# Rebalancing of the output-weight parking, residual parking and paired output products: engines, delays, PSUM banks, statistics and stores

A Trainium2 kernel in Tile, reviewed for correctness before it was run.

## The reference

~~~python
import math
import jax, jax.numpy as jnp
from jax import lax
import numpy as np
D_MODEL = 1024
BATCH = 1
SEQ = 1024
DEPTH = 1
DEC_BATCH = 1
DEC_SEQ = 1024
PAST_LEN = 128
N_MEM = 256
DA_HEADS = 4
DA_DH = D_MODEL // 16
DA_DV = 2 * DA_DH
DA_W = DA_HEADS * DA_DV
CV_W = D_MODEL // 4
CONV_K = 3
MX_HEADS = 4
MX_DH = D_MODEL // 16
MX_W = MX_HEADS * MX_DH
MIX_W = DA_W + CV_W + MX_W
QK_W = 2 * DA_HEADS * DA_DH
SPLITS = (QK_W, QK_W, DA_W, DA_W, CV_W, CV_W, CV_W, CV_W, MX_W, MX_W)
IN_W = sum(SPLITS)
ROPE_THETA = 500000.0
ROT_DIM = DA_DH // 4
Q_BLOCK = 128
ALPHA = (2 * DEPTH) ** 0.25
BETA = (8 * DEPTH) ** -0.25
LN_EPS = 1e-5
kernel_name = "hybrid_diffattn_shortconv_memxattn_encoder"
def layer_norm(x, g, b):
    x32 = x.astype(jnp.float32)
    mu = jnp.mean(x32, axis=-1, keepdims=True)
    var = jnp.mean(jnp.square(x32 - mu), axis=-1, keepdims=True)
    y = (x32 - mu) * lax.rsqrt(var + LN_EPS) * g.astype(jnp.float32) + b.astype(jnp.float32)
    return y.astype(x.dtype)
def rms_norm(x, g):
    x32 = x.astype(jnp.float32)
    y = x32 * lax.rsqrt(jnp.mean(jnp.square(x32), axis=-1, keepdims=True) + LN_EPS) * g.astype(jnp.float32)
    return y
def rope_tables(seq_len):
    inv_freq = ROPE_THETA ** (-jnp.arange(0, ROT_DIM, 2, dtype=jnp.float32) / ROT_DIM)
    ang = jnp.arange(seq_len, dtype=jnp.float32)[:, None] * inv_freq[None, :]
    return jnp.cos(ang), jnp.sin(ang)
def partial_rope(x, cos, sin):
    xr = x[..., :ROT_DIM].astype(jnp.float32)
    xp = x[..., ROT_DIM:]
    half = ROT_DIM // 2
    x1, x2 = xr[..., :half], xr[..., half:]
    c = cos[None, :, None, None, :]
    s = sin[None, :, None, None, :]
    rot = jnp.concatenate([x1 * c - x2 * s, x2 * c + x1 * s], axis=-1).astype(x.dtype)
    return jnp.concatenate([rot, xp], axis=-1)
def diff_attention(q, k, v, lam, lam_init, subln_g):
    B, S = q.shape[0], q.shape[1]
    nb = S // Q_BLOCK
    scale = DA_DH ** -0.5
    qb = jnp.moveaxis(q.reshape(B, nb, Q_BLOCK, DA_HEADS, 2, DA_DH), 1, 0)
    def block(qblk):
        s = jnp.einsum('bqhcd,bkhcd->bhcqk', qblk, k).astype(jnp.float32) * scale
        p = jax.nn.softmax(s, axis=-1)
        a = p[:, :, 0] - lam * p[:, :, 1]
        return jnp.einsum('bhqk,bkhd->bqhd', a.astype(v.dtype), v)
    o = lax.map(block, qb)
    o = jnp.moveaxis(o, 0, 1).reshape(B, S, DA_HEADS, DA_DV)
    o = rms_norm(o, subln_g) * (1.0 - lam_init)
    return o.reshape(B, S, DA_W).astype(v.dtype)
def short_conv(u, w):
    C = u.shape[-1]
    return lax.conv_general_dilated(
        u, w[:, None, :].astype(u.dtype), window_strides=(1,),
        padding=((CONV_K // 2, CONV_K // 2),),
        dimension_numbers=('NWC', 'WIO', 'NWC'), feature_group_count=C)
def memory_attention(q, mem, w_mem_kv):
    B, S = q.shape[0], q.shape[1]
    kv = mem @ w_mem_kv
    k, v = jnp.split(kv, 2, axis=-1)
    qh = q.reshape(B, S, MX_HEADS, MX_DH)
    kh = k.reshape(B, N_MEM, MX_HEADS, MX_DH)
    vh = v.reshape(B, N_MEM, MX_HEADS, MX_DH)
    s = jnp.einsum('bqhd,bkhd->bhqk', qh, kh).astype(jnp.float32) * (MX_DH ** -0.5)
    p = jax.nn.softmax(s, axis=-1).astype(v.dtype)
    o = jnp.einsum('bhqk,bkhd->bqhd', p, vh)
    return o.reshape(B, S, MX_W)
def encoder_layer(x, mem, w_in, w_mem_kv, lam_q1, lam_k1, lam_q2, lam_k2, subln_g,
                  conv_w, w_o, ln_g, ln_b, cos, sin, layer_idx):
    B, S, _ = x.shape
    proj = x @ w_in
    idx = []
    acc = 0
    for w in SPLITS[:-1]:
        acc += w
        idx.append(acc)
    q_da, k_da, v_da, g_da, b_cv, c_cv, h_cv, g_cv, q_mx, g_mx = jnp.split(proj, idx, axis=-1)
    lam_init = 0.8 - 0.6 * math.exp(-0.3 * layer_idx)
    lam = (jnp.exp(jnp.sum(lam_q1.astype(jnp.float32) * lam_k1.astype(jnp.float32)))
           - jnp.exp(jnp.sum(lam_q2.astype(jnp.float32) * lam_k2.astype(jnp.float32))) + lam_init)
    q = partial_rope(q_da.reshape(B, S, DA_HEADS, 2, DA_DH), cos, sin)
    k = partial_rope(k_da.reshape(B, S, DA_HEADS, 2, DA_DH), cos, sin)
    v = v_da.reshape(B, S, DA_HEADS, DA_DV)
    o_da = diff_attention(q, k, v, lam, lam_init, subln_g) * jax.nn.silu(g_da)
    o_cv = b_cv * short_conv(c_cv * h_cv, conv_w) * jax.nn.silu(g_cv)
    o_mx = memory_attention(q_mx, mem, w_mem_kv) * jax.nn.silu(g_mx)
    out = jnp.concatenate([o_da, o_cv, o_mx], axis=-1) @ w_o
    return layer_norm(ALPHA * x + out, ln_g, ln_b)
def trunk(x, mem, in_ln_g, in_ln_b, w_in, w_mem_kv, lam_q1, lam_k1, lam_q2, lam_k2,
          subln_g, conv_w, w_o, ln_g, ln_b):
    cos, sin = rope_tables(x.shape[1])
    h = layer_norm(x, in_ln_g, in_ln_b)
    for l in range(DEPTH):
        h = encoder_layer(h, mem, w_in[l], w_mem_kv[l], lam_q1[l], lam_k1[l], lam_q2[l], lam_k2[l],
                          subln_g[l], conv_w[l], w_o[l], ln_g[l], ln_b[l], cos, sin, l)
    return h
def setup_inputs(seed: int = 0) -> dict:
    key = jax.random.key(seed)
    ks = jax.random.split(key, 17)
    f32 = jnp.float32
    v_start = 2 * QK_W
    col_scale = jnp.ones((IN_W,), f32).at[v_start:v_start + DA_W].set(BETA)
    w_in = jax.random.normal(ks[4], (DEPTH, D_MODEL, IN_W), f32) * (D_MODEL ** -0.5) * col_scale
    kv_scale = jnp.ones((2 * MX_W,), f32).at[MX_W:].set(BETA)
    w_mem_kv = jax.random.normal(ks[5], (DEPTH, D_MODEL, 2 * MX_W), f32) * (D_MODEL ** -0.5) * kv_scale
    return {
        "x_prompt": jax.random.normal(ks[0], (BATCH, SEQ, D_MODEL), f32),
        "x_sample": jax.random.normal(ks[1], (DEC_BATCH, DEC_SEQ, D_MODEL), f32),
        "mem_prompt": jax.random.normal(ks[2], (BATCH, N_MEM, D_MODEL), f32),
        "mem_sample": jax.random.normal(ks[3], (DEC_BATCH, N_MEM, D_MODEL), f32),
        "in_ln_g": 1.0 + 0.02 * jax.random.normal(ks[6], (D_MODEL,), f32),
        "in_ln_b": 0.02 * jax.random.normal(ks[7], (D_MODEL,), f32),
        "w_in": w_in,
        "w_mem_kv": w_mem_kv,
        "lam_q1": 0.1 * jax.random.normal(ks[8], (DEPTH, DA_DH), f32),
        "lam_k1": 0.1 * jax.random.normal(ks[9], (DEPTH, DA_DH), f32),
        "lam_q2": 0.1 * jax.random.normal(ks[10], (DEPTH, DA_DH), f32),
        "lam_k2": 0.1 * jax.random.normal(ks[11], (DEPTH, DA_DH), f32),
        "subln_g": 1.0 + 0.02 * jax.random.normal(ks[12], (DEPTH, DA_DV), f32),
        "conv_w": jax.random.normal(ks[13], (DEPTH, CONV_K, CV_W), f32) * (CONV_K ** -0.5),
        "w_o": jax.random.normal(ks[14], (DEPTH, MIX_W, D_MODEL), f32) * (MIX_W ** -0.5) * BETA,
        "ln_g": 1.0 + 0.02 * jax.random.normal(ks[15], (DEPTH, D_MODEL), f32),
        "ln_b": 0.02 * jax.random.normal(ks[16], (DEPTH, D_MODEL), f32),
    }
def reference(x_prompt, x_sample, mem_prompt, mem_sample, in_ln_g, in_ln_b, w_in, w_mem_kv,
              lam_q1, lam_k1, lam_q2, lam_k2, subln_g, conv_w, w_o, ln_g, ln_b):
    y_prompt = trunk(x_prompt, mem_prompt, in_ln_g, in_ln_b, w_in, w_mem_kv, lam_q1, lam_k1,
                     lam_q2, lam_k2, subln_g, conv_w, w_o, ln_g, ln_b)
    y_sample = trunk(x_sample, mem_sample, in_ln_g, in_ln_b, w_in, w_mem_kv, lam_q1, lam_k1,
                     lam_q2, lam_k2, subln_g, conv_w, w_o, ln_g, ln_b)
    return (y_prompt, y_sample)
_first_inputs = setup_inputs
def setup_inputs(seed=0):
    import zlib
    import numpy as np
    out = dict(_first_inputs(seed))
    spreads = {}
    factors = {'mem_prompt': 6.467,
     'mem_sample': 6.359,
     'w_mem_kv': 5.586,
     'lam_q1': 3.358,
     'lam_k1': 8.0,
     'lam_q2': 8.0,
     'subln_g': 8.0,
     'ln_g': 2.857,
     'ln_b': 2.858}
    for name, (base, spread) in spreads.items():
        noise = np.random.default_rng([zlib.crc32(name.encode()), seed]).standard_normal(out[name].shape)
        drawn = base * np.exp(spread * noise) if base else spread * noise
        out[name] = __import__('jax').numpy.asarray(drawn.astype(out[name].dtype))
    for name, factor in factors.items():
        out[name] = (out[name] * factor).astype(out[name].dtype)
    return out
_narrow_inputs = setup_inputs
def setup_inputs(seed=0):
    out = dict(_narrow_inputs(seed))
    wider = {'lam_k1': 3.49,
     'lam_q2': 12.0,
     'lam_k2': 3.03,
     'subln_g': 8.72,
     'ln_g': 3.21,
     'ln_b': 3.21}
    for name, times in wider.items():
        mean = out[name].mean()
        out[name] = (mean + times * (out[name] - mean)).astype(out[name].dtype)
    return out
_drawn_inputs = setup_inputs
def setup_inputs(seed=0):
    import zlib
    import numpy as np
    out = dict(_drawn_inputs(seed))
    spreads = {}
    factors = {}
    for name, (base, spread) in spreads.items():
        noise = np.random.default_rng([zlib.crc32(name.encode()), seed]).standard_normal(out[name].shape)
        drawn = base * np.exp(spread * noise) if base else spread * noise
        out[name] = __import__('jax').numpy.asarray(drawn.astype(out[name].dtype))
    for name, factor in factors.items():
        out[name] = (out[name] * factor).astype(out[name].dtype)
    return out
~~~

## The kernel before

This version passed the check below.

Parts that the change does not touch are left out, as marked.

~~~python
import heapq
import math
from contextlib import ExitStack
import numpy as np
import concourse.bass as bass
import concourse.tile as tile
from concourse import mybir
from concourse.masks import make_identity
from concourse._compat import with_exitstack
F32 = mybir.dt.float32
F32R = mybir.dt.float32r
AF = mybir.ActivationFunctionType
ALU = mybir.AluOpType
AX = mybir.AxisListType
PSUM = bass.MemoryType.PSUM
DRAM = bass.MemoryType.DRAM
P = 128
D = 1024
S = 1024
HS = 512
KB = D // P
H = 4
DH = 64
NMEM = 256
ROT = 16
THETA = 500000.0
ALPHA = 2.0 ** 0.25
EPS = 1e-5
LAM_INIT = 0.8 - 0.6 * math.exp(0.0)
QSCALE = DH ** -0.5
Q0, K0, V0, G0 = 0, 512, 1024, 1536
CB, CC, CH, CG = 2048, 2304, 2560, 2816
QM, GM = 3072, 3328
MKV = 3584
X1, X2, X3 = 3000, 4200, 6200
PD = 1000
TX = (8600, 10600, 14400, 16400, 20500, 22500, 26500, 28500)
TN, TM = 2300, 4500
N0, N1 = 19700, 34000
P2 = 2000
WS = 2500, 5000
W0, W1 = 2500, 1500
LAG = 2200
FD = 800
RD = 2500
MD = 800
XB = 2600
RP = 162000
WP, WP1 = 4500, 9000
PARK, PGAP = (0, 3, 6, 9, 12, 16), 12000
GD = 3500
WD = 2600
SETS = (("Q", 4), ("K", 4), ("V", 4), ("G", 4), ("CB", 2), ("CC", 2), ("CH", 2), ("CG", 2),
        ("QM", 2), ("GM", 2), ("MK", 2), ("MV", 2))
TILE = {}
# ... lines 56 to 58 left out
NT = len(TILE)
SWAP = list(range(8, 16)) + list(range(8)) + list(range(16, 32))
MEMORDER = (0, 2, 1, 3)
# ... lines 62 to 92 left out
def encoder(ctx, tc, x0, x1, xt1, memt, wt, wo, cols, lam4, rope, ln_rows, y0, y1):
    nc = tc.nc
    X, Y = (x0, x1), (y0, y1)
# ... lines 96 to 98 left out
    pool = ctx.enter_context(tc.tile_pool(name="sb", bufs=1))
    dram = ctx.enter_context(tc.tile_pool(name="dr", bufs=1, space=DRAM))
    psS = ctx.enter_context(tc.tile_pool(name="psS", bufs=2, space=PSUM))
    psF = ctx.enter_context(tc.tile_pool(name="psF", bufs=1, space=PSUM))
    psX = ctx.enter_context(tc.tile_pool(name="psX", bufs=1, space=PSUM))
    psO = ctx.enter_context(tc.tile_pool(name="psO", bufs=1, space=PSUM))
    BUFS = dict(wraw=2, wh=2, wl=2, kh=2, kl=2, qh=3, ql=3, vh=2, vl=2, e0=8, ev=5, gt=2, og=2, r0=4, small=16)
    def sb(shape, dt, tag, name):
        return pool.tile(shape, dt, tag=tag, name=name, bufs=BUFS.get(tag, 1))
    def bank(shape, name):
        return psX.tile(shape, F32, tag="x", name=name)
    dma = nc.sync.dma_start
    V, G, A, T = nc.vector, nc.gpsimd, nc.scalar, nc.tensor
    def hi_of(out, x, scale=1.0):
        G.tensor_scalar(out, x, scale, 1.0, op0=ALU.mult, op1=ALU.mult)
    def lo_of(out, x, hi, eng=None):
        (eng or V).tensor_tensor(out, x, hi.bitcast(F32), op=ALU.subtract)
    def flat(t, offset, ap):
        return bass.AP(tensor=t.tensor, offset=t.offset + offset, ap=ap)
    const = {}
    def constants():
        ident = const["ident"] = pool.tile([P, P], F32, name="ident")
        make_identity(nc, ident)
        ones = const["ones"] = pool.tile([P, 1], F32, name="ones")
        G.memset(ones, 1.0)
        mhalf = const["mhalf"] = pool.tile([P, 8], F32, name="mhalf")
        G.memset(mhalf, -0.5)
        ccol = const["ccol"] = pool.tile([P, 32], F32, name="ccol")
# ... lines 127 to 130 left out
    def small_constants():
        ccol, lamt = const["ccol"], const["lamt"]
        gain = const["gain"] = pool.tile([P, 1], F32, name="gain")
        V.tensor_scalar(gain, ccol[:, 22:23], 0.5 * (1.0 - LAM_INIT), None, op0=ALU.mult)
        cwh = const["cwh"] = pool.tile([P, 2, 3], F32, name="cwh")
        V.tensor_scalar(cwh, ccol[:, 16:22].rearrange("p (j k) -> p j k", j=2), 0.5, None, op0=ALU.mult)
        lpr = sb([P, 2, DH], F32, "sq", "lpr")
        V.tensor_tensor(lpr[:, 0], lamt[:, 0], lamt[:, 1], op=ALU.mult)
        V.tensor_tensor(lpr[:, 1], lamt[:, 2], lamt[:, 3], op=ALU.mult)
        ls = pool.tile([P, 2], F32, name="ls")
        V.reduce_sum(ls, lpr, axis=AX.X)
        le = pool.tile([P, 2], F32, name="le")
        lam = pool.tile([P, 1], F32, name="lam")
        lamneg = const["lamneg"] = pool.tile([P, 1], F32, name="lamneg")
        def close():
            V.tensor_scalar(lam, le[:, 0:1], le[:, 1:2], LAM_INIT, op0=ALU.subtract, op1=ALU.add)
            V.tensor_scalar(lamneg, lam, -1.0, None, op0=ALU.mult)
        after(3000, lambda: A.activation(le, ls, AF.Exp))
        after(6000, close)
    def dt_(shape, name):
        return dram.tile(shape, F32, name=name)
# ... lines 152 to 158 left out
    wt_d = dt_([4, 4, 2, P, HS], "wot")
    r_d = [dt_([S, D], f"res{g}") for g in range(2)]
    h_d = [dt_([KB, 2, P, HS], f"h{i}") for i in range(2)]
    stats = [pool.tile([P, 2, 8], F32, name=f"st{g}") for g in range(2)]
# ... lines 163 to 167 left out
    def row_stats(g, t, xt):
        st = stats[g]
        bs = sb([P, 2, 6], F32, "small", "bs")
        for j in range(2):
            V.bn_stats(bs[:, j, :], xt[:, j * HS:(j + 1) * HS])
        mv = sb([P, 2], F32, "small", "mv")
        V.bn_aggr(mv, bs)
        nm = sb([P, 2], F32, "small", "nm")
        V.tensor_scalar(nm[:, 0:1], mv[:, 0:1], -1.0, None, op0=ALU.mult)
        V.tensor_scalar(nm[:, 1:2], mv[:, 1:2], EPS, None, op0=ALU.add)
        def finish():
            G.tensor_tensor(st[:, 1, t:t + 1], nm[:, 1:2], const["mhalf"][:, 0:1], op=ALU.pow)
# ... lines 180 to 188 left out
    def norm_transpose(half, kb):
        gcol, bcol = const["ccol"][:, 0:8], const["ccol"][:, 8:16]
        pt = psS.tile([P, S], F32, tag="s", name="pt")[:, 0:HS]
# ... lines 192 to 198 left out
    def keep_stats():
        def turn():
            pw = bank([16, P], "pst")
            T.transpose(pw, stats[1].rearrange("p i t -> p (i t)"), const["ident"])
            rw = sb([16, P], F32, "ev", "strw")
# ... lines 204 to 215 left out
    def park_rows(half, kb):
# ... lines 217 to 229 left out
        def close():
            G.tensor_tensor(x, x, shift, op=ALU.add)
            hi = sb([P, HS], F32R, tag, "hhi")
            hi_of(hi, x)
            def low():
                V.tensor_tensor(x, x, hi.bitcast(F32), op=ALU.subtract)
                after(2000, lambda: dma(h_d[half][kb, 0], hi.bitcast(F32)))
                after(2000, lambda: dma(h_d[half][kb, 1], x))
# ... lines 238 to 249 left out
    def weights_load(key, c=slice(0, D)):
# ... lines 251 to 265 left out
        dma(raws[key][:, c], wt[TILE[key]][:, c])
    def weights_split(key, eng=None, parts=1):
        if key not in split:
            weights_load(key)
        if key not in split:
# ... lines 271 to 274 left out
            if parts > 1:
                for i, c in enumerate(halves):
                    if key[1] and i == 0:
                        A.activation(wh[:, c], raw[:, c], AF.Copy)
                    else:
                        hi_of(wh[:, c], raw[:, c])
                    lo_of(wl[:, c], raw[:, c], wh[:, c], V if key[1] and i == 0 else G)
            elif fillers.i < n_first:
                A.activation(wh, raw, AF.Copy) if fillers.i < 4 else hi_of(wh, raw)
                for c, e in zip(halves, (V, G)):
                    lo_of(wl[:, c], raw[:, c], wh[:, c], e)
            else:
                hi_of(wh, raw)
                if eng is V:
                    after(1500, lambda: lo_of(wl, raw, wh, V))
                else:
                    lo_of(wl, raw, wh, G)
            split[key] = wh, wl
            if fillers.i >= n_first - 5:
                pd = dt_([2, P, D], f"w{TILE[key]}")
                def park():
                    for d, t in zip(pd, (wh, wl)):
                        dma(d, t.bitcast(F32))
                    parked[key] = pd
                after(WP1 if fillers.i < n_first else WP, park)
    class Fillers:
        def __init__(self, items):
            self.items = items
            self.i = self.k = self.bank = 0
            self.tiles = [(it[0], it[1]) if it[0] not in ("do", "out", "pair") else None for it in items]
        def done(self):
            return self.i >= len(self.items)
        def deep(self):
            return until[7] <= self.i < until[9]
        def ahead(self, i):
            out = []
            for key in self.tiles[i:]:
                if key is not None and (not out or out[-1] != key):
                    out.append(key)
                if len(out) == 3:
                    break
            return out
        def step(self):
            while not self.done() and self.items[self.i][0] == "do":
                self.items[self.i][1]()
                self.i += 1
# ... lines 321 to 356 left out
            if self.k == 1:
                if self.i == 3:
                    after(2600, lambda key=self.keys[1]: weights_split(key))
                elif len(self.keys) > 1:
                    weights_split(self.keys[1], None if self.tiles[self.i] == self.tiles[self.i - 1] or self.i < n_first else V)
                if len(self.keys) > 2 and (self.keys[2] not in parked or self.deep()):
                    load = lambda key=self.keys[2]: weights_load(key)
                    load() if self.i < n_first else after(WD, load)
# ... lines 365 to 370 left out
        def next_bank(self, name):
            self.bank ^= 1
            return psF.tile([P, HS], F32, tag=f"f{self.bank}", name=name)
        def left(self):
            return sum(KB for it in self.items[self.i:] if it[0] != "do") - self.k
    def store(dst, src, ns=1500):
        after(ns, lambda: dma(dst, src))
    QT, KT = {}, {}
    def rotated(ps, half, scale, outs):
# ... lines 380 to 385 left out
        def join():
            G.tensor_tensor(sw, sw, r[:, 1, c], op=ALU.mult)
            G.tensor_tensor(t, t, sw, op=ALU.add)
            after(RD, lambda: A.activation(hi, t, AF.Copy, scale=scale))
            after(RD + 1000, lambda: V.scalar_tensor_tensor(
                lo, t, scale, hi.bitcast(F32), op0=ALU.mult, op1=ALU.subtract))
        after(1500, join)
    def evac_q(ps, j, g, half):
# ... lines 394 to 400 left out
    def evac_v(ps, j, g, half):
# ... lines 402 to 406 left out
        def turn():
            pt = bank([P, 4, P], "pvt")
            for i in range(4):
                T.transpose(pt[:, i, :], s[:, i * P:(i + 1) * P], const["ident"])
# ... lines 411 to 416 left out
    def silu2(out, ps):
        th = sb([P, HS], F32, "ev", "tanh")
        A.activation(th, ps, AF.Tanh, scale=0.5)
        V.scalar_tensor_tensor(out, th, 1.0, ps, op0=ALU.add, op1=ALU.mult)
    def evac_gate(dst):
        def go(ps, j, g, half):
            s = sb([P, HS], F32, "ev", "gs")
            silu2(s, ps)
            store(dst[g][j, :, half * HS:half * HS + HS], s, 2500)
        return go
    def evac_qm(ps, j, g, half):
# ... lines 428 to 443 left out
    def evac_ch(ps, j, g, half):
# ... lines 445 to 450 left out
        if half == 1:
# ... lines 452 to 454 left out
            for k in (1, 2):
                for i in range(2):
                    c = slice(i * HS, i * HS + HS)
                    after(1500 * (2 * k + i), lambda c=c, k=k: V.scalar_tensor_tensor(
                        y[:, c], u[:, k + c.start:k + c.stop], cwh[:, j, k:k + 1], y[:, c], op0=ALU.mult, op1=ALU.add))
    def evac_cb(ps, j, g, half):
        y = cv["y"][:, half * HS:half * HS + HS]
        V.tensor_tensor(y, ps, y, op=ALU.mult)
    def evac_cg(ps, j, g, half):
# ... lines 464 to 466 left out
        def join():
            G.tensor_tensor(s2, s2, y[:, half * HS:half * HS + HS], op=ALU.mult)
            store(mix_d[g][half][4 + j], s2, 2000)
        after(2000, join)
    memh, mraw = [], []
# ... lines 472 to 482 left out
    def evac_mk(ps, j, g, half):
        s = sb([P, HS], F32, "ev", "mks")
        A.activation(s, ps, AF.Copy)
        store(km_d[j], s)
    def evac_mv(ps, j, g, half):
        s = sb([P, HS], F32, "ev", "mvs")
        A.activation(s, ps, AF.Copy)
        def turn():
            pt = bank([P, 4, P], "pmt")
            for i in range(4):
                T.transpose(pt[:, i, :], s[:, i * P:(i + 1) * P], const["ident"])
            o = sb([P, 4, P], F32, "ev", "mvo")
            A.activation(o, pt, AF.Copy)
            fl.pe(440)
            store(vm_d.rearrange("t p c -> p t c")[:, :, j * P:(j + 1) * P], o)
        extra.append((fl.t + 2000, turn))
    EVAC = dict(Q=evac_q, K=evac_k, V=evac_v, G=evac_gate(g_d), CB=evac_cb, CC=evac_cc, CH=evac_ch,
                CG=evac_cg, QM=evac_qm, GM=evac_gate(gm_d), MK=evac_mk, MV=evac_mv)
    extra, busy = [], [0.0]
    def run_extra():
        while extra:
            due = min(extra, key=lambda x: x[0])
            if due[0] > fl.t or busy[0] > fl.t:
                return
            extra.remove(due)
            due[1]()
            busy[0] = fl.t + XB
    class Job:
        def __init__(self, g, h, half):
            self.g, self.h, self.half = g, h, half
            self.mem = h is None
            self.tiles, self.late = [], []
        def load_memory(self):
# ... lines 516 to 539 left out
        def score(self, qt):
# ... lines 541 to 543 left out
            ps = [psS.tile([P, S], F32, tag="s", name="ps") for c in range(2)]
# ... lines 545 to 560 left out
            def combine():
# ... lines 562 to 564 left out
                V.tensor_copy(self.r0[:, qt:qt + 1], r[:, 0:1])
                V.scalar_tensor_tensor(e[0], e[1], st, e[0], op0=ALU.mult, op1=ALU.add)
            self.late.append(after(4500, combine))
            self.tiles.append(e[0])
            fl.pe(1400)
        def score_mem(self, qt):
            ps = psS.tile([P, S], F32, tag="s", name="ps")
# ... lines 572 to 596 left out
        def turn(self, s):
# ... lines 598 to 600 left out
            pt = psS.tile([P, S], F32, tag="s", name="pt")
# ... lines 602 to 612 left out
        def av(self, s):
# ... lines 614 to 618 left out
            if s == 0 or self.mem:
                self.po = psO.tile([P, HS], F32, tag="o", name="po")
            for u in range(2):
# ... lines 622 to 626 left out
                else:
                    k, end = 2 * s + u, s == 3 and u == 1
                    vh, vl = vhl[self.g, self.h]
                    T.matmul(self.po, vh[:, k, :], th[:, c], start=k == 0, stop=False)
# ... lines 631 to 637 left out
        def end_mem(self, h):
# ... lines 639 to 642 left out
            A.activation(og[r0:r0 + DH, :], po[DH:P, :], AF.Copy)
            V.tensor_tensor(og[r0:r0 + DH, :], po[0:DH, :], og[r0:r0 + DH, :], op=ALU.add)
            if h % 2 == 1:
                gt = self.gt[p]
                V.scalar_tensor_tensor(og, og, 0.5, gt, op0=ALU.mult, op1=ALU.mult)
                store(mix_d[self.g][self.half][6 + p], og)
        def end_head(self):
            po = self.po
# ... lines 651 to 655 left out
        def rms(self):
            pr = bank([P, 4], "pr")
            for i in range(4):
                T.matmul(pr[:, i:i + 1], self.sq[:, i * P:(i + 1) * P], const["ones"], start=True, stop=True)
# ... lines 660 to 662 left out
            G.tensor_tensor(ms, ms, r0, op=ALU.mult)
            G.tensor_scalar(ms, ms, 1.0, EPS, op0=ALU.mult, op1=ALU.add)
            G.tensor_tensor(ms, ms, const["mhalf"][:, 0:4], op=ALU.pow)
            G.tensor_tensor(rs, ms, r0, op=ALU.mult)
            g, h, half, og = self.g, self.h, self.half, self.og
            rd = dram.tile([4, P], F32, name=f"rd{g}_{h}_{half}")
            def rows():
                pw = bank([4, P], "pw")
                T.transpose(pw, rs, const["ident"])
                rw = sb([4, P], F32, "sq", "rw")
# ... lines 673 to 679 left out
                def fin():
                    G.tensor_tensor(og, og, self.rb, op=ALU.mult)
                    store(mix_d[g][half][h], og)
                after(13500, fin)
            extra.append((fl.t + 6000, rows))
            fl.pe(100)
    def job_steps(job, prev, prev2, nxt):
        out = []
        memory = nxt and nxt.mem and not job.mem
        for s in range(4):
            if not job.mem:
                out.append([lambda s=s: job.score(s)])
            else:
                out.append([lambda i=i: job.score(i) for i in (s, s + 1)] if s % 2 == 0 else [])
            if s == 0 and prev2:
                out[-1].append(lambda: prev2.av(3))
            if s and prev:
                out[-1].append(lambda s=s: prev.av(s - 1))
            if prev and s == (0 if prev.mem else 1):
                out[-1].append(lambda: after(GD, prev.load_gates))
            out += [[], [lambda s=s: prev.turn(s)] if prev else [], [], [], []]
            if s == 1 and memory:
                out[-1].append(nxt.load_memory)
            out.append([])
            if s == 2 and memory:
                out[-1].append(nxt.split_memory)
            if s == 3 and nxt and nxt.mem and job.mem:
                out[-1].append(lambda: (setattr(nxt, "k", job.k), setattr(nxt, "v", job.v)))
        return out
    def run(steps, until):
        total = fillers.left() - sum(KB for it in fillers.items[until:] if it[0] != "do")
        done = 0
        for n, step in enumerate(steps):
            for fn in step:
                fn()
            while done < total * (n + 1) // len(steps):
                fillers.step()
                done += 1
                run_extra()
    def park_unit(n, x, dst):
        hi = sb([P, HS], F32R, ("kmh", "kml")[n % 2], "whi")
        hi_of(hi, x)
        after(1500, lambda: V.tensor_tensor(x, x, hi.bitcast(F32), op=ALU.subtract))
        def out():
            dma(dst[0], hi.bitcast(F32))
            dma(dst[1], x)
        after(3800, out)
    def park_wo(r):
        def block(t, kb, n):
            dma(t, wo[kb * P:(kb + 1) * P, n * HS:(n + 1) * HS])
            return t
        def new():
            return sb([P, HS], F32, "ev", "wob")
        xx = sb([P, 2, HS], F32, "vm", "wox")
        b11, b12 = block(xx[:, 0], r, 0), block(xx[:, 1], r, 1)
        def sums():
            yy, t2 = sb([P, 2, HS], F32, "wraw", "woy"), new()
            b22, b21 = block(yy[:, 0], r + 4, 1), block(yy[:, 1], r + 4, 0)
            def go():
                V.tensor_tensor(b22, b22, b12, op=ALU.subtract)
                G.tensor_tensor(b12, b12, b11, op=ALU.subtract)
                V.tensor_tensor(t2, b22, b11, op=ALU.add)
                V.tensor_tensor(b21, b21, t2, op=ALU.subtract)
                for i, (x, dst) in enumerate(((b22, wt_d[2, r]), (t2, wt_d[1, r]), (b21, wt_d[3, r]),
                                              (b12, wt_d[0, r]), (b11, wo_d[r, 0]))):
                    after(1500 + 2200 * i, lambda i=i, x=x, dst=dst: park_unit(i, x, dst))
            after(5000, go)
        after(1000, sums)
        for i, (kb, n) in enumerate(((r, 1), (r + 4, 0), (r + 4, 1))):
            def alone(i=i, kb=kb, n=n):
                x = block(new(), kb, n)
                after(4000, lambda: park_unit(i + 1, x, wo_d[kb, n]))
            after(21000 + 3500 * i, alone)
    resid = {}
    def park_residual(i):
        if i == 0:
            ag = resid["g"] = sb([P, D], F32, "vm", "ag")
            dma(ag, flat(ln_rows, 0, [[0, P], [1, D]]))
            resid["b"] = [sb([P, HS], F32, ("kmh", "kml")[n], "ab") for n in range(2)]
            for n in range(2):
                dma(resid["b"][n], flat(ln_rows, D + n * HS, [[0, P], [1, HS]]))
            def scale():
                for r in (ag, *resid["b"]):
                    G.tensor_scalar(r, r, ALPHA, 1.0, op0=ALU.mult, op1=ALU.mult)
            after(3500, scale)
        g, t = i // 8, i % 8
        x = sb([P, D], F32, "wraw", "xres")
        dma(x, X[g][t * P:(t + 1) * P, :])
        st = stats[g]
        after(4000, lambda: A.activation(x, x, AF.Identity, bias=st[:, 0, t:t + 1], scale=st[:, 1, t:t + 1]))
        after(5500, lambda: V.tensor_tensor(x, x, resid["g"], op=ALU.mult))
        for n in range(2):
            c = slice(n * HS, n * HS + HS)
            after(7000, lambda n=n, c=c: G.tensor_tensor(x[:, c], x[:, c], resid["b"][n], op=ALU.add))
        after(10500, lambda: dma(r_d[g][t * P:(t + 1) * P, :], x))
    def load_wo(n, gap):
        def step(kb):
            W[kb, n] = [sb([P, HS], F32R, f"{s}{kb}_{n}", f"wo{s}{kb}_{n}") for s in "hl"]
            for t, src in zip(W[kb, n], wo_d[kb, n]):
                dma(t.bitcast(F32), src)
        for kb in range(KB):
            after(kb * gap, lambda kb=kb: step(kb))
    def load_sums(i, tags):
        ts = [[sb([P, 2, HS], F32R, tag, "wot") for j in range(2)] for tag in tags]
        for j in range(2):
            for s in range(2):
                dma(ts[s][j].bitcast(F32), wt_d[i, 2 * j:2 * j + 2, s].rearrange("r p c -> p r c"))
        W["T", i] = [[ts[s][r // 2][:, r % 2] for s in range(2)] for r in range(4)]
    def load_rows():
        for name, tag, i in (("lg", "qh", 2), ("lb", "ql", 3)):
            W[name] = [sb([P, HS], F32, tag, name) for n in range(2)]
            for n in range(2):
                dma(W[name][n], flat(ln_rows, i * D + n * HS, [[0, P], [1, HS]]))
    def load_mix(g, t, tag):
        mr = sb([P, KB, P], F32, tag, "mraw")
        dma(mr, mix_d[g][t // 4].rearrange("k p c -> p k c")[:, :, (t % 4) * P:(t % 4 + 1) * P])
        return mr
    def residuals(g, p):
        i = (4 * g + p) % 3
        if i == 0:
            both = sb([P, 2, D], F32, "rope", "xr")
            xs = [both[:, 0], both[:, 1]]
        else:
            xs = [sb([P, D], F32, tag, "xr") for tag in (("cu", "cy"), ("e1", "vm"))[i - 1]]
        for j, x in enumerate(xs):
            dma(x, r_d[g][(2 * p + j) * P:(2 * p + j + 1) * P, :])
        return xs
    def stat_of(y, n, bs):
        if n == 0 and bs[0] is None:
            bs[0] = sb([P, 2, 6], F32, "small", "bso")
        V.bn_stats(bs[0][:, n, :], y[:, n * HS:n * HS + HS])
    def normalise(g, t, y, bs, mixed):
        mv = sb([P, 2], F32, "small", "mvo")
        V.bn_aggr(mv, bs)
        ve = sb([P, 1], F32, "small", "veo")
        G.tensor_scalar(ve, mv[:, 1:2], 1.0, EPS, op0=ALU.mult, op1=ALU.add)
        G.tensor_tensor(ve, ve, const["mhalf"][:, 0:1], op=ALU.pow)
        halves = [slice(n * HS, n * HS + HS) for n in range(2)]
        def out(c):
            dst = Y[g][t * P:(t + 1) * P, c]
            if g == 0 and t < 4:
                store(dst, y[:, c], 3000)
            else:
                A.dma_start(dst, y[:, c])
        def centre(n, c):
            V.scalar_tensor_tensor(y[:, c], y[:, c], mv[:, 0:1], W["lg"][n], op0=ALU.subtract, op1=ALU.mult)
        def scale(n, c):
            V.scalar_tensor_tensor(y[:, c], y[:, c], ve, W["lb"][n], op0=ALU.mult, op1=ALU.add)
            out(c)
        def close(n, c):
            G.tensor_tensor(y[:, c], y[:, c], W["lb"][n], op=ALU.add)
            after(2000, lambda: out(c))
        if not mixed:
            for n, c in enumerate(halves):
                after(FD * n, lambda n=n, c=c: centre(n, c))
                after(FD * (2 + n), lambda n=n, c=c: scale(n, c))
            return
        nb = sb([P, 1], F32, "small", "nbo")
        G.tensor_tensor(nb, mv[:, 0:1], ve, op=ALU.mult)
        G.tensor_scalar(nb, nb, -1.0, 1.0, op0=ALU.mult, op1=ALU.mult)
# ... lines 840 to 843 left out
    class Out:
        def __init__(self, g, t):
            self.g, self.t = g, t
            self.bs = [None]
        def load(self):
            self.mr = load_mix(self.g, self.t, "wraw")
# ... lines 850 to 858 left out
        def passes(self, n, kb):
# ... lines 860 to 863 left out
            for ti, (a, b) in enumerate(((self.mh, wh), (self.mh, wl), (self.ml, wh))):
                T.matmul(self.ps, a[:, kb, :], b, start=kb == 0 and ti == 0, stop=kb == KB - 1 and ti == 2)
            if kb == KB - 1:
                c = slice(n * HS, n * HS + HS)
                V.tensor_tensor(self.xt[:, c], self.ps, self.xt[:, c], op=ALU.add)
                stat_of(self.xt, n, self.bs)
                if n == 1:
                    normalise(self.g, self.t, self.xt, self.bs[0], False)
            fl.pe(650)
    class Pair:
        ORDER = (("A", 0, 0, None), ("S12", 1, 1, 1), ("A", 1, 0, None), ("S12", 0, 2, 0), ("S34", 0, 3, 2), ("S34", 1, 2, None),
                 ("A22", 0, 3, 3))
        def __init__(self, g, p):
            self.g, self.p = g, p
            self.bs = [None], [None]
            self.ops = {}
        def load(self):
            self.mr = [load_mix(self.g, 2 * self.p + j, ("wh", "wl")[j]).rearrange("p k c -> p (k c)") for j in range(2)]
            self.x = residuals(self.g, self.p)
        def sums(self):
            lo, hi = slice(0, HS), slice(HS, D)
            m1, m2 = self.mr
            self.s = [sb([P, HS], F32, tag, "sums") for tag in ("gt", "gt", "og", "og")]
            s1, s2, s3, s4 = self.s
            G.tensor_tensor(s1, m2[:, lo], m2[:, hi], op=ALU.add)
            G.tensor_tensor(s2, s1, m1[:, lo], op=ALU.subtract)
            def rest():
                G.tensor_tensor(s3, m1[:, lo], m2[:, lo], op=ALU.subtract)
                G.tensor_tensor(s4, m1[:, hi], s2, op=ALU.subtract)
            self.rest = after(4000, rest)
        def splits(self, name):
            if name == "A":
                hi, lo = sb([P, D], F32R, "wh", "ah"), sb([P, D], F32R, "wl", "al")
# ... lines 897 to 900 left out
            else:
                tags = ("wraw", "wraw") if name == "S12" else ("th", "tl")
                hi, lo = [sb([P, D], F32R, tag, "sh") for tag in tags]
                if name == "S34":
                    self.rest()
                i = 0 if name == "S12" else 2
                parts = [(slice(j * HS, j * HS + HS), self.s[i + j]) for j in range(2)]
            for c, x in parts:
                A.activation(hi[:, c], x, AF.Copy)
                lo_of(lo[:, c], x, hi[:, c])
            self.ops[name] = hi, lo
        def step(self, i, kk):
            nxt = self.nxt
            name, half, bank_, ti = self.ORDER[i]
            if kk == 0:
                if i == 0:
                    self.f = [fillers.next_bank("pa"), fillers.next_bank("pb")]
                if i == 3:
                    s = psS.tile([P, S], F32, tag="s", name="pcd")
                    self.f += [s[:, 0:HS], s[:, HS:S]]
                if i == 1 and nxt:
                    nxt.load()
            ps = self.f[bank_]
            b = W["T", ti][kk] if ti is not None else W[((0, 0), None, (4, 0), None, None, (4, 1))[i][0] + kk, (0, 0, 0, 0, 0, 1)[i]]
            ah, al = [t[:, half * HS + kk * P:half * HS + (kk + 1) * P] for t in self.ops[name]]
            first = i in (0, 1, 3, 4) and kk == 0
            for n, (x, y) in enumerate(((ah, b[0]), (ah, b[1]), (al, b[0]))):
                T.matmul(ps, x, y, start=first and n == 0, stop=kk == 3 and n == 2, skip_group_check=i in (2, 5, 6))
            fl.pe(650)
            if kk == 3:
                self.after_product(i)
        def after_product(self, i):
            nxt, f, (x1, x2) = self.nxt, self.f, self.x
            lo, hi = slice(0, HS), slice(HS, D)
            if i == 0:
                self.s1 = sb([P, HS], F32, "ev", "s1")
                A.activation(self.s1, f[0], AF.Copy)
            if i == 1:
                self.u = sb([P, HS], F32, "ev", "u")
                V.tensor_tensor(self.u, f[1], self.s1, op=ALU.add)
                G.tensor_tensor(x1[:, hi], x1[:, hi], self.u, op=ALU.add)
                G.tensor_tensor(x2[:, lo], x2[:, lo], self.u, op=ALU.add)
            if i == 2:
                V.tensor_tensor(x1[:, lo], f[0], x1[:, lo], op=ALU.add)
                stat_of(x1, 0, self.bs[0])
                if nxt:
                    nxt.sums()
                    nxt.splits("A")
            if i == 3:
                self.s5 = sb([P, HS], F32, "ev", "s5")
                A.activation(self.s5, f[2], AF.Copy)
                G.tensor_tensor(x2[:, hi], x2[:, hi], self.s5, op=ALU.add)
                if nxt:
                    nxt.splits("S12")
            if i == 4:
                w = sb([P, HS], F32, "ev", "w7")
                V.tensor_tensor(w, f[3], self.u, op=ALU.add)
                V.tensor_tensor(x2[:, hi], x2[:, hi], w, op=ALU.add)
            if i == 5:
                V.tensor_tensor(x1[:, hi], f[2], x1[:, hi], op=ALU.add)
                stat_of(x1, 1, self.bs[0])
                normalise(self.g, 2 * self.p, x1, self.bs[0][0], False)
            if i == 6:
                V.tensor_tensor(x2[:, lo], f[3], x2[:, lo], op=ALU.add)
                stat_of(x2, 0, self.bs[1])
                stat_of(x2, 1, self.bs[1])
                normalise(self.g, 2 * self.p + 1, x2, self.bs[1][0], nxt is not None)
                if nxt:
                    nxt.splits("S34")
                    nxt.splits("A22")
    def items(g, names, halves):
        return [(n.rstrip("0123456789"), int(n.lstrip("BCGHKMQV") or 0), g, half)
                for n in names.split() for half in halves]
    both, last, ends = (0, 1), "G3 QM0 QM1 GM0 GM1", "GM0 GM1 CB1 CG1"
    plan = [
        [(0, "V0 G0", (1,)), (0, "K1", both)], [(0, "Q1 V1 CC0", both)], [(0, "G1 CH0 CB0", both)],
        [(0, "CG0 Q2 K2 V2", both)], [(0, "G2 CC1 CH1", both)], [(0, "CB1 Q3 K3 V3", both)],
        [(0, "CG1", both), (0, last, (0,))], [(0, last, (1,))],
        [(1, "Q0 K0 V0 G0 G1", (0,))], [(1, "G1 G0 V0 K0 Q0", (1,))],
        [(1, "K1 V1", both)], [(1, "Q1 CC0", both)], [(1, "CH0 CB0", both)], [(1, "Q2 K2 V2", both)],
        [(1, "G2 CG0", both)], [(1, "Q3 K3 V3", both)], [(1, "G3 QM0", both), (1, "QM1", (0,))],
        [(1, "QM1", (1,)), (1, "CC1 CH1", both)], [(1, ends, (0,))], [(1, ends, (1,))],
    ]
    its = [("MK", 0, 0, 0), ("MK", 1, 0, 0), ("MV", 0, 0, 0), ("MV", 1, 0, 0)]
# ... lines 985 to 992 left out
    pairs = [Pair(0, 2), Pair(0, 3)] + [Pair(1, p) for p in range(4)]
    for p, q in zip(pairs, pairs[1:] + [None]):
        p.nxt = q
    def start_out():
        outs[0].load()
# ... lines 998 to 1003 left out
    def tail_done():
        assert tail, "the sums' buffers are not free yet"
    n_last = len(its) - 1
    its[n_last + 1:] = [do(outs[1].prepare), do(lambda: load_wo(1, W1)), do(lambda: load_sums(2, ("kh", "kl")))]
    its[n_last - 1:n_last - 1] = [do(start_out, 1500)]
    until[-1] = len(its)
    its += [do(outs[2].load), ("out", 0, 0, 0), do(outs[2].prepare, P2), do(outs[2].residual), ("out", 1, 0, 0), do(load_rows),
            ("out", 2, 0, 0), ("out", 0, 0, 1), do(outs[3].load), ("out", 1, 0, 1), do(outs[3].prepare), do(pairs[0].load),
            ("out", 2, 0, 1), do(tail_done), ("out", 3, 0, 0), do(lambda: load_sums(1, ("e0", "e0"))), do(lambda: load_sums(0, ("e0", "e0"))),
            do(pairs[0].sums), do(lambda: pairs[0].splits("A"), 3000), do(lambda: pairs[0].splits("S12"), 4500),
            do(lambda: pairs[0].splits("S34"), 6000), do(lambda: pairs[0].splits("A22"), 7000),
            ("out", 3, 0, 1), do(lambda: load_sums(3, ("vh", "vl")))]
    its += [("pair", i, 0, 0) for i in range(len(pairs))]
    fillers = Fillers(its)
    early = []
    jobs = [Job(g, h, half) for g in range(2) for h in (0, 1, 2, 3, None) for half in range(2)]
    a, b = slice(0, HS), slice(HS, D)
    weights_load(("MK", 0), a)
# ... lines 1022 to 1051 left out
    while fillers.i < n_first:
        fillers.step()
        run_extra()
        while early and early[0][0] <= fl.t:
            early.pop(0)[1]()
    prev = prev2 = None
    for n, job in enumerate(jobs):
        if n == 19:
            load_wo(0, W0)
        if n < 2:
            for i in range(4):
                after(1000 + 8000 * i, lambda t=4 * n + i: stats_step(t))
        if n in (7, 8):
            fetch_rows(n - 7, 2500)
        if n == 11:
            for r in range(4):
                after(6000 + 38000 * r, lambda r=r: park_wo(r))
            for i in range(16):
                after(RP + 6000 * i, lambda i=i: park_residual(i))
        if 2 <= n <= 6:
            for i in range(PARK[n - 2], PARK[n - 1]):
                after(1500 + PGAP * (i - PARK[n - 2]), lambda i=i: park_rows(i // KB, i % KB))
        run(job_steps(job, prev, prev2, jobs[n + 1] if n + 1 < len(jobs) else None), until[n])
        prev, prev2 = job, prev
    for s in range(4):
        prev.av(s - 1) if s else prev2.av(3)
        if s == 0:
            after(GD, prev.load_gates)
        for k in range(2):
            fillers.step()
            run_extra()
        prev.turn(s)
        for k in range(7):
            fillers.step()
            run_extra()
    prev.av(3)
    tail.append(True)
# ... lines 1089 to 1091 left out
def kernel(x_prompt, x_sample, mem_prompt, mem_sample, in_ln_g, in_ln_b, w_in, w_mem_kv,
# ... lines 1093 to 1113 left out
    args = [nc.dram_tensor(n, v.shape, mybir.dt.from_np(v.dtype), kind="ExternalInput").ap() for n, v in arrays.items()]
    args += [nc.dram_tensor(f"out_{i}", (S, D), F32, kind="ExternalOutput").ap() for i in range(2)]
    with tile.TileContext(nc) as tc:
        encoder(tc, *args)
    r = run_bass_kernel_spmd(nc, [arrays], core_ids=[0])
    return tuple(r.results[0][f"out_{i}"].reshape(1, S, D) for i in range(2))
~~~

## The change

The change moves the subtractions and sums that prepare the output weights from the vector engine to GpSimd and respaces the deferred steps to suit the slower engine. In the paired (Winograd-style) output products, the two later accumulators leave the shared score pool for the `psX` and `psO` banks, which are idle by then. The next pair's `sums` and its `A` and `S12` operand splits are issued one product later, and half of the second tile's statistics is taken as soon as that half is final. Most output stores go through the sync queue with a short delay instead of the activation queue.

~~~diff
--- before.py
+++ after.py
@@ -718,9 +718,9 @@
                 run_extra()
     def park_unit(n, x, dst):
         hi = sb([P, HS], F32R, ("kmh", "kml")[n % 2], "whi")
         hi_of(hi, x)
-        after(1500, lambda: V.tensor_tensor(x, x, hi.bitcast(F32), op=ALU.subtract))
+        after(300, lambda: G.tensor_tensor(x, x, hi.bitcast(F32), op=ALU.subtract))
         def out():
             dma(dst[0], hi.bitcast(F32))
             dma(dst[1], x)
         after(3800, out)
@@ -735,22 +735,22 @@
         def sums():
             yy, t2 = sb([P, 2, HS], F32, "wraw", "woy"), new()
             b22, b21 = block(yy[:, 0], r + 4, 1), block(yy[:, 1], r + 4, 0)
             def go():
-                V.tensor_tensor(b22, b22, b12, op=ALU.subtract)
+                G.tensor_tensor(b22, b22, b12, op=ALU.subtract)
                 G.tensor_tensor(b12, b12, b11, op=ALU.subtract)
-                V.tensor_tensor(t2, b22, b11, op=ALU.add)
-                V.tensor_tensor(b21, b21, t2, op=ALU.subtract)
+                G.tensor_tensor(t2, b22, b11, op=ALU.add)
+                G.tensor_tensor(b21, b21, t2, op=ALU.subtract)
                 for i, (x, dst) in enumerate(((b22, wt_d[2, r]), (t2, wt_d[1, r]), (b21, wt_d[3, r]),
                                               (b12, wt_d[0, r]), (b11, wo_d[r, 0]))):
-                    after(1500 + 2200 * i, lambda i=i, x=x, dst=dst: park_unit(i, x, dst))
+                    after(4500 + 2600 * i, lambda i=i, x=x, dst=dst: park_unit(i, x, dst))
             after(5000, go)
         after(1000, sums)
         for i, (kb, n) in enumerate(((r, 1), (r + 4, 0), (r + 4, 1))):
             def alone(i=i, kb=kb, n=n):
                 x = block(new(), kb, n)
                 after(4000, lambda: park_unit(i + 1, x, wo_d[kb, n]))
-            after(21000 + 3500 * i, alone)
+            after(19500 + 4000 * i, alone)
     resid = {}
     def park_residual(i):
         if i == 0:
             ag = resid["g"] = sb([P, D], F32, "vm", "ag")
@@ -766,13 +766,13 @@
         x = sb([P, D], F32, "wraw", "xres")
         dma(x, X[g][t * P:(t + 1) * P, :])
         st = stats[g]
         after(4000, lambda: A.activation(x, x, AF.Identity, bias=st[:, 0, t:t + 1], scale=st[:, 1, t:t + 1]))
-        after(5500, lambda: V.tensor_tensor(x, x, resid["g"], op=ALU.mult))
+        after(6000, lambda: V.tensor_tensor(x, x, resid["g"], op=ALU.mult))
         for n in range(2):
             c = slice(n * HS, n * HS + HS)
-            after(7000, lambda n=n, c=c: G.tensor_tensor(x[:, c], x[:, c], resid["b"][n], op=ALU.add))
-        after(10500, lambda: dma(r_d[g][t * P:(t + 1) * P, :], x))
+            after(7600, lambda n=n, c=c: G.tensor_tensor(x[:, c], x[:, c], resid["b"][n], op=ALU.add))
+        after(10800, lambda: dma(r_d[g][t * P:(t + 1) * P, :], x))
     def load_wo(n, gap):
         def step(kb):
             W[kb, n] = [sb([P, HS], F32R, f"{s}{kb}_{n}", f"wo{s}{kb}_{n}") for s in "hl"]
             for t, src in zip(W[kb, n], wo_d[kb, n]):
@@ -804,9 +804,9 @@
         for j, x in enumerate(xs):
             dma(x, r_d[g][(2 * p + j) * P:(2 * p + j + 1) * P, :])
         return xs
     def stat_of(y, n, bs):
-        if n == 0 and bs[0] is None:
+        if bs[0] is None:
             bs[0] = sb([P, 2, 6], F32, "small", "bso")
         V.bn_stats(bs[0][:, n, :], y[:, n * HS:n * HS + HS])
     def normalise(g, t, y, bs, mixed):
         mv = sb([P, 2], F32, "small", "mvo")
@@ -816,10 +816,10 @@
         G.tensor_tensor(ve, ve, const["mhalf"][:, 0:1], op=ALU.pow)
         halves = [slice(n * HS, n * HS + HS) for n in range(2)]
         def out(c):
             dst = Y[g][t * P:(t + 1) * P, c]
-            if g == 0 and t < 4:
-                store(dst, y[:, c], 3000)
+            if g == 0 or t < 6:
+                store(dst, y[:, c], 3000 if g == 0 and t < 4 else 1500)
             else:
                 A.dma_start(dst, y[:, c])
         def centre(n, c):
             V.scalar_tensor_tensor(y[:, c], y[:, c], mv[:, 0:1], W["lg"][n], op0=ALU.subtract, op1=ALU.mult)
@@ -915,10 +915,9 @@
             if kk == 0:
                 if i == 0:
                     self.f = [fillers.next_bank("pa"), fillers.next_bank("pb")]
                 if i == 3:
-                    s = psS.tile([P, S], F32, tag="s", name="pcd")
-                    self.f += [s[:, 0:HS], s[:, HS:S]]
+                    self.f += [bank([P, HS], "pc"), psO.tile([P, HS], F32, tag="o", name="pd")]
                 if i == 1 and nxt:
                     nxt.load()
             ps = self.f[bank_]
             b = W["T", ti][kk] if ti is not None else W[((0, 0), None, (4, 0), None, None, (4, 1))[i][0] + kk, (0, 0, 0, 0, 0, 1)[i]]
@@ -942,29 +941,29 @@
                 G.tensor_tensor(x2[:, lo], x2[:, lo], self.u, op=ALU.add)
             if i == 2:
                 V.tensor_tensor(x1[:, lo], f[0], x1[:, lo], op=ALU.add)
                 stat_of(x1, 0, self.bs[0])
-                if nxt:
-                    nxt.sums()
-                    nxt.splits("A")
             if i == 3:
                 self.s5 = sb([P, HS], F32, "ev", "s5")
                 A.activation(self.s5, f[2], AF.Copy)
                 G.tensor_tensor(x2[:, hi], x2[:, hi], self.s5, op=ALU.add)
                 if nxt:
-                    nxt.splits("S12")
+                    nxt.sums()
+                    nxt.splits("A")
             if i == 4:
                 w = sb([P, HS], F32, "ev", "w7")
                 V.tensor_tensor(w, f[3], self.u, op=ALU.add)
                 V.tensor_tensor(x2[:, hi], x2[:, hi], w, op=ALU.add)
+                stat_of(x2, 1, self.bs[1])
+                if nxt:
+                    after(1500, lambda: nxt.splits("S12"))
             if i == 5:
                 V.tensor_tensor(x1[:, hi], f[2], x1[:, hi], op=ALU.add)
                 stat_of(x1, 1, self.bs[0])
                 normalise(self.g, 2 * self.p, x1, self.bs[0][0], False)
             if i == 6:
                 V.tensor_tensor(x2[:, lo], f[3], x2[:, lo], op=ALU.add)
                 stat_of(x2, 0, self.bs[1])
-                stat_of(x2, 1, self.bs[1])
                 normalise(self.g, 2 * self.p + 1, x2, self.bs[1][0], nxt is not None)
                 if nxt:
                     nxt.splits("S34")
                     nxt.splits("A22")
@@ -1066,9 +1065,9 @@
         if n == 11:
             for r in range(4):
                 after(6000 + 38000 * r, lambda r=r: park_wo(r))
             for i in range(16):
-                after(RP + 6000 * i, lambda i=i: park_residual(i))
+                after(RP + 6300 * i, lambda i=i: park_residual(i))
         if 2 <= n <= 6:
             for i in range(PARK[n - 2], PARK[n - 1]):
                 after(1500 + PGAP * (i - PARK[n - 2]), lambda i=i: park_rows(i // KB, i % KB))
         run(job_steps(job, prev, prev2, jobs[n + 1] if n + 1 < len(jobs) else None), until[n])
~~~

## The check

The check is the build for the chip, then a run in the instruction-level simulator with its race detector on. The run must end, and the outputs must be finite and agree with the reference within bounds. The ways it can end:

A. it passes
B. a data race: two accesses to the same memory (SBUF, PSUM or DRAM) that nothing orders, a PSUM bank conflict among them
C. a semaphore race: a wait that different increments can meet, or an increment or clear that is not ordered with a wait and can change what the wait sees
D. deadlock or hang: instructions wait on each other for ever, whether the build finds the cycle, the simulator stops, or the run times out
E. NaN or inf turns up in an output or on the way
F. wrong values: finite, but they differ from the reference by more than the check allows
G. a read of memory that was never written or still holds another tile's data, or an access out of bounds
H. the build refuses the kernel: no space, an operand or instruction that the hardware rules do not allow, or a check of the builder such as low-precision accumulation
I. the chip stops the program with an error

## The review, before the run

**New PSUM homes for `f[2]` and `f[3]`.** `bank([P, HS], "pc")` and `psO.tile([P, HS], F32, tag="o", name="pd")` are 2 KiB each, one bank, like the tiles already under those tags. The total stays 4 + 2 + 1 + 1 = 8 banks.
- Each pool has one buffer. `pc` is last read at product 5 and the next pair first writes it at its product 3. `pd` is last read at product 6 and next written at product 4.
- The earlier tenants `po`, `pw` and `pr` belong to jobs that end before `tail.append(True)`, and `tail_done` asserts this before the pairs run; `pvt` belongs to `evac_v`, whose filler items come before the pairs.

**Accumulation bits.** Products 3 and 4 start with `first`, and 5 and 6 continue without it. Nothing else starts a group in those banks in between, so P5+P3 and P7−P4 still add. The PSUM page's rule that a `first_mm` clears a whole bank does no harm, because each accumulator owns its bank.

**Algebra.** x2's upper half receives `u` at 1, `s5` at 3 and `w` at 4, and nothing afterwards. `stat_of(x2, 1, ...)` at product 4 therefore sees final data. `if bs[0] is None` lets the upper half allocate the tile. Both halves are written before `bn_aggr`, and `small` has 16 buffers.

**Later splits.**
- `nxt.sums()` and `splits("A")` come at product 3, and the latter reuses `wh`/`wl`. The current `ah`/`al` are last used at product 2.
- `after(1500, lambda: nxt.splits("S12"))` is issued after product 4. Product 5 alone advances the clock 4 × 650 = 2600, so `ops["S12"]` exists before the next pair's product 1. The two `wraw` slots it takes are free after product 3.
- `rest` still comes due or is forced by `splits("S34")`, with `gt`/`og` two deep.

**Delayed stores.** Residual buffers rotate over three pairs. A tile from pair q−3 is overwritten when pair q loads, in product 1 of pair q−1. That is a whole pair (28 × 650 = 18200) plus a product after its normalise, against a few microseconds of delays. The last two tiles (t = 6, 7 of g = 1) keep `A.dma_start`, so their store adds no nested delay to the final drain.

**Weight parking.** All new GpSimd operands are SBUF, and `lo_of` already runs there. `b22`, `b12`, `t2`, `b21` keep their order, and `b11` is split only after `t2` has read it. From a block's start:
- Units run at 10500, 13100, 15700, 18300, 20900, with stores 3800 later. `kmh` is reused at 15700 after a store at 14300, and at 20900 after 19500. `kml` is reused at 18300 after 16900.
- The lone blocks split at 23500, 27500, 31500. The first reuses `kml` after a store at 22100. That margin is 1400, where it used to be 7100, and event drift could eat it.
- If drift does eat it, the new `whi` waits for the old tile's DMA. That DMA needs nothing from the new tile, so this is a stall and not a cycle.
- The last store is near 120000 + 35300 = 155300, before `RP` = 162000.

**Residual parking (least trusted).** `resid["g"]` sits in `vm` and `resid["b"]` in `kmh`/`kml`, tags whose names suggest the memory job also uses them.
- Their last uses move from about 257500 and 259000 to 262500 and 264100 after job 11 starts.
- `load_memory` for job 18 is issued in job 17. With 232 filler steps in jobs 11 to 16 and roughly 14500 per job for attention, a rough estimate puts it at 255000 and `split_memory` near 267000. The exact figure is in omitted lines.
- Even if the memory tiles come first in code, their first write waits on the residual chain. By its operands, that chain (`wraw` load, activation, vector multiply, GpSimd add, store) needs no memory tile; whether it would stand behind that write in code order is not checked here.
- `wraw` is safe: residual i+2 begins at 12600, after the store at 10800.

**Other.** `r_d`, `wt_d` and `wo_d` are still written long before they are loaded. No dtype or arithmetic changes. The waits are left to Tile throughout.

Chances: A 86%, B 2%, C 1%, D 6%, E 1%, F 1%, G 1%, H 2%, I 0%.

Forecast: A.

## The result

The version passed the check. It also gave the right result on a Trainium2 chip.

## An earlier try

An earlier version of this change deadlocked:

~~~text
DeadlockException: Deadlock detected!
Tile xres_7703 (needed by I-7704, InstDMACopy from kernel.py::767) is waiting for a slot of tag 'wraw' of pool 'sb' (bufs=2); all of that tag's slots are held by xres_7582, xres_7638.
Tile ps_7845 (needed by I-7847, InstMatmult from kernel.py::551) is waiting for a slot of tag 's' of pool 'psS' (bufs=2); all of that tag's slots are held by ps_7844, pt_7783.
If the tiles on a line above must be live at the same time, raise bufs= for their tag or give some of them another tag.
  line 1115, in kernel: with tile.TileContext(nc) as tc:
~~~

From that version to this one:

~~~diff
--- before.py
+++ after.py
@@ -761,23 +761,23 @@
             def scale():
                 for r in (ag, *resid["b"]):
                     G.tensor_scalar(r, r, ALPHA, 1.0, op0=ALU.mult, op1=ALU.mult)
             after(3500, scale)
         g, t = i // 8, i % 8
         x = sb([P, D], F32, "wraw", "xres")
         dma(x, X[g][t * P:(t + 1) * P, :])
         st = stats[g]
         after(4000, lambda: A.activation(x, x, AF.Identity, bias=st[:, 0, t:t + 1], scale=st[:, 1, t:t + 1]))
-        after(6500, lambda: V.tensor_tensor(x, x, resid["g"], op=ALU.mult))
+        after(6000, lambda: V.tensor_tensor(x, x, resid["g"], op=ALU.mult))
         for n in range(2):
             c = slice(n * HS, n * HS + HS)
-            after(8500, lambda n=n, c=c: G.tensor_tensor(x[:, c], x[:, c], resid["b"][n], op=ALU.add))
-        after(11800, lambda: dma(r_d[g][t * P:(t + 1) * P, :], x))
+            after(7600, lambda n=n, c=c: G.tensor_tensor(x[:, c], x[:, c], resid["b"][n], op=ALU.add))
+        after(10800, lambda: dma(r_d[g][t * P:(t + 1) * P, :], x))
     def load_wo(n, gap):
         def step(kb):
             W[kb, n] = [sb([P, HS], F32R, f"{s}{kb}_{n}", f"wo{s}{kb}_{n}") for s in "hl"]
             for t, src in zip(W[kb, n], wo_d[kb, n]):
                 dma(t.bitcast(F32), src)
         for kb in range(KB):
             after(kb * gap, lambda kb=kb: step(kb))
     def load_sums(i, tags):
         ts = [[sb([P, 2, HS], F32R, tag, "wot") for j in range(2)] for tag in tags]
@@ -811,20 +811,20 @@
     def normalise(g, t, y, bs, mixed):
         mv = sb([P, 2], F32, "small", "mvo")
         V.bn_aggr(mv, bs)
         ve = sb([P, 1], F32, "small", "veo")
         G.tensor_scalar(ve, mv[:, 1:2], 1.0, EPS, op0=ALU.mult, op1=ALU.add)
         G.tensor_tensor(ve, ve, const["mhalf"][:, 0:1], op=ALU.pow)
         halves = [slice(n * HS, n * HS + HS) for n in range(2)]
         def out(c):
             dst = Y[g][t * P:(t + 1) * P, c]
-            if g == 0 and t < 4:
-                store(dst, y[:, c], 3000)
+            if g == 0 or t < 6:
+                store(dst, y[:, c], 3000 if g == 0 and t < 4 else 1500)
             else:
                 A.dma_start(dst, y[:, c])
         def centre(n, c):
             V.scalar_tensor_tensor(y[:, c], y[:, c], mv[:, 0:1], W["lg"][n], op0=ALU.subtract, op1=ALU.mult)
         def scale(n, c):
             V.scalar_tensor_tensor(y[:, c], y[:, c], ve, W["lb"][n], op0=ALU.mult, op1=ALU.add)
             out(c)
         def close(n, c):
             G.tensor_tensor(y[:, c], y[:, c], W["lb"][n], op=ALU.add)
@@ -1060,19 +1060,19 @@
         if n < 2:
             for i in range(4):
                 after(1000 + 8000 * i, lambda t=4 * n + i: stats_step(t))
         if n in (7, 8):
             fetch_rows(n - 7, 2500)
         if n == 11:
             for r in range(4):
                 after(6000 + 38000 * r, lambda r=r: park_wo(r))
             for i in range(16):
-                after(RP + 6000 * i, lambda i=i: park_residual(i))
+                after(RP + 6300 * i, lambda i=i: park_residual(i))
         if 2 <= n <= 6:
             for i in range(PARK[n - 2], PARK[n - 1]):
                 after(1500 + PGAP * (i - PARK[n - 2]), lambda i=i: park_rows(i // KB, i % KB))
         run(job_steps(job, prev, prev2, jobs[n + 1] if n + 1 < len(jobs) else None), until[n])
         prev, prev2 = job, prev
     for s in range(4):
         prev.av(s - 1) if s else prev2.av(3)
         if s == 0:
             after(GD, prev.load_gates)
~~~

## Which parts matter

Each of these was run through the same check:

- the change without its part at lines 722 to 745 (from `after(1500, lambda: V.tensor_tensor(x, x, hi.bitcast(F32), op=ALU.subt`) of the kernel before: passed the check
- the change without its part at lines 752 to 774 (from `after(21000 + 3500 * i, alone)`) of the kernel before: passed the check

## Why

**Residual parking, `wraw`.** This is where the earlier try stuck. `x = sb([P, D], F32, "wraw", "xres")` takes one of two slots, so residual i+2 needs the slot of residual i, which is free after `dma(r_d[g][t * P:(t + 1) * P, :], x)`.

Counted in the code's own delays from residual i's start, the margin between that store and the load of i+2 is:
- kernel before: 2 × 6000 − 10500 = 1500, passed;
- earlier try: 12000 − 11800 = 200, deadlocked;
- this version: 2 × 6300 − 10800 = 1800, passed;
- this version without the part at lines 752 to 774: 12600 − 10500 = 2100, passed.

In the deadlock text the holders `xres_7582` and `xres_7638` come first in code order, and the waiter `xres_7703` comes after them. Its first write, `I-7704` at line 767, is `dma(x, X[g][t * P:(t + 1) * P, :])`. The waiter needs a holder's chain of activation, multiply, add and store to end.

A likely mechanism follows. The starts `RP + 6000 * i` are all set in one loop, while the store delay counts from the moment `park_residual` really runs. A start more than 200 late, with the start of i+2 on time, would then put the store behind the load of i+2 in code. The definition of `after` is left out, so this is an inference.

The second line of the message has `pt_7783` first in code order, then `ps_7844` and `ps_7845`. The last is needed by a matmul at line 551, inside `score`. Which instructions join the two waits is not printed.

The step to this version changed the residual delays, the spacing and the stores in `normalise` together. Both waits lie in the attention jobs, and in the printed lines `normalise` is called from later filler items. The delays are therefore the likelier cure, but no run separates them.

**Weight parking.** The units of one block reuse `kmh` and `kml` 1400 after the previous store (15700 against 14300), where the kernel before had 600 (11900 against 11300). The first lone block reuses `kml` 1400 after a store, where it used to have 7100. Leaving out the part at lines 722 to 745 passed, so the move to GpSimd is not what makes the version hold. The operand chain `b22`, `t2`, `b21` keeps its code order, and Tile orders it.

**PSUM.** `pc` and `pd` live one bank each in single-slot tags. Products 3 and 4 open them through `first = i in (0, 1, 3, 4) and kk == 0`. Products 5 and 6 add to them, and the reads after those products close them before the next pair's products 3 and 4. Had 5 or 6 been in `first`, the earlier sum would have been lost (not run).

**Statistics.** Product 4 now calls `stat_of(x2, 1, self.bs[1])` before the lower half. With the old test `n == 0 and bs[0] is None`, `bs[0]` would still be `None` and indexing it would stop the build in Python (not run). The upper half of `x2` gets its last add at product 4, so the early reading is final.

**Splits.** `after(1500, lambda: nxt.splits("S12"))` has products 5 and 6 and the next pair's product 0 ahead of its use, 12 × 650 = 7800. A delay past that would raise a missing key in `self.ops[name]` (not run).

## On a chip

The chip gave the right result for the inputs tried. One point a simulator need not show is that consecutive GpSimd instructions do not synchronise its cores (the Trainium skill, GPSIMD Engine Reference). By the code, the moved chain is elementwise on the same partitions, so of the values that GpSimd wrote, each core reads its own; the rest were loaded by DMA.

## The review in hindsight

The forecast was right. The PSUM, accumulation-bit and statistics steps closed the structural doubts, though the algebra step misplaced `u`: product 1 adds it to the upper half of `x1` and the lower half of `x2`, and it reaches the upper half of `x2` inside `w` at product 4, so the conclusion still holds. The step "residual i+2 begins at 12600, after the store at 10800" covers the place where the earlier try deadlocked.

There is a real flaw in weight. That step was given one line as safe, while the section's distrust went to `vm`, `kmh` and `kml`. A margin of 1800 between times set in advance and delays nested in callbacks is the number most likely to matter, and it was not compared with the 1500 of the kernel before.

For a late reuse of `kml` the review said "this is a stall and not a cycle", reasoning that the old tile's DMA needs nothing from the new tile. The earlier try had the same look on `wraw`: the residual chain in its visible lines needs nothing from the waiting tile, yet the build reported a deadlock. The argument was too strong, even though the `kml` margin held.

## What to carry to other kernels

When deferred steps reuse a tag with few slots, list each reuse as start of the new tile minus last access of the old one, and compare that margin with the version that passed. On `wraw` here, the version with 200 deadlocked, while those with 1500, 1800 and 2100 passed. Do not write off a late slot as a mere stall because the holder's remaining work looks independent. When a statistic or accumulator is taken in a new order, check that its allocation no longer depends on the old first call.
